# S5 stage output product with the operand roles exchanged: four groups on four PSUM partition blocks, then an evacuation and a transpose back before the GELU

A Trainium2 kernel in raw Bass, reviewed for correctness before it was run.

## The reference

~~~python
import math
import jax
import jax.numpy as jnp
from jax import lax
import numpy as np
D_MODEL = 2048
BATCH = 1
SEQ = 256
DEPTH = 1
CTX_LEN = 256
GRID_W = 64
EPS = 1e-6
F32 = jnp.float32
S5_WIDTH = D_MODEL // 2
S5_GROUP = 16
S5_GROUPS = S5_WIDTH // S5_GROUP
S5_STATE = 64
SCAN_CHUNK = 128
LRU_WIDTH = D_MODEL // 2
LRU_HEADS = 16
LRU_BLOCK = LRU_WIDTH // LRU_HEADS
LRU_C = 8.0
CONV_W = 4
CONV_PAD_LO = (CONV_W - 1) // 2
CONV_PAD_HI = CONV_W - 1 - CONV_PAD_LO
N_KEYS = 128
N_EXPERTS = N_KEYS * N_KEYS
PEER_HEADS = 8
PEER_TOPK = 16
PEER_DKEY = 256
PEER_HALF = PEER_DKEY // 2
TOKEN_BLOCK = 128
IN_WIDTH = S5_WIDTH + 2 * LRU_WIDTH + 2 * D_MODEL
kernel_name = 'hybrid_s5_rglru_peer_dit'
def rmsnorm(t, g):
    tf = t.astype(F32)
    y = tf * lax.rsqrt(jnp.mean(tf * tf, axis=-1, keepdims=True) + EPS)
    return (y * g.astype(F32)).astype(t.dtype)
def modulate(t, shift, scale):
    return t * (1 + scale) + shift
def flip_seq(t, rev):
    return jnp.flip(t, axis=1) if rev else t
def linear_combine(e1, e2):
    a1, b1 = e1
    a2, b2 = e2
    return a1 * a2, a2 * b1 + b2
def to_colmajor(t, rows):
    bsz, _, w = t.shape
    return t.reshape(bsz, rows, GRID_W, w).transpose(0, 2, 1, 3)
def from_colmajor(t):
    bsz, gw, rows, w = t.shape
    return t.transpose(0, 2, 1, 3).reshape(bsz, rows * gw, w)
def dwconv(t, w, b):
    out = lax.conv_general_dilated(t, w[:, None, :], window_strides=(1,),
                                   padding=[(CONV_PAD_LO, CONV_PAD_HI)],
                                   dimension_numbers=('NWC', 'WIO', 'NWC'),
                                   feature_group_count=t.shape[-1])
    return out + b
def s5_scan(u, h0, a_bar, b_bar, c_mat, with_output):
    bsz, length = u.shape[0], u.shape[1]
    n_chunks = length // SCAN_CHUNK
    u_chunks = u.reshape(bsz, n_chunks, SCAN_CHUNK, S5_GROUPS, S5_GROUP).swapaxes(0, 1)
    a_seq = jnp.broadcast_to(a_bar, (bsz, SCAN_CHUNK, S5_GROUPS, S5_STATE))
    def step(h, u_blk):
        bu = jnp.einsum('btgh,gph->btgp', u_blk.astype(jnp.complex64), b_bar)
        bu = bu.at[:, 0].add(a_bar * h)
        _, hs = lax.associative_scan(linear_combine, (a_seq, bu), axis=1)
        y = jnp.einsum('btgp,ghp->btgh', hs, c_mat).real if with_output else None
        return hs[:, -1], y
    h_last, y = lax.scan(step, h0, u_chunks)
    if with_output:
        y = y.swapaxes(0, 1).reshape(bsz, length, S5_GROUPS, S5_GROUP)
    return y, h_last
def s5_mixer(u_lat, u_ctx, need_ctx, a_re, a_im, log_dt, b_re, b_im, c_re, c_im, d_skip, w_glu):
    dtype = u_lat.dtype
    bsz = u_lat.shape[0]
    ul = u_lat.astype(F32).reshape(bsz, -1, S5_GROUPS, S5_GROUP)
    uc = u_ctx.astype(F32).reshape(bsz, -1, S5_GROUPS, S5_GROUP)
    d_g = d_skip.astype(F32).reshape(S5_GROUPS, S5_GROUP)
    y_lat = d_g * ul
    y_ctx = d_g * uc if need_ctx else None
    for d in range(2):
        rev = d == 1
        lam = lax.complex(a_re[d].astype(F32), a_im[d].astype(F32))
        dt = jnp.exp(log_dt[d].astype(F32))[:, None]
        a_bar = jnp.exp(lam * dt)
        b_bar = ((a_bar - 1.0) / lam)[..., None] * lax.complex(b_re[d].astype(F32), b_im[d].astype(F32))
        c_mat = lax.complex(c_re[d].astype(F32), c_im[d].astype(F32))
        h0 = jnp.zeros((bsz, S5_GROUPS, S5_STATE), jnp.complex64)
        yc, hc = s5_scan(flip_seq(uc, rev), h0, a_bar, b_bar, c_mat, need_ctx)
        yl, _ = s5_scan(flip_seq(ul, rev), hc, a_bar, b_bar, c_mat, True)
        y_lat = y_lat + flip_seq(yl, rev)
        if need_ctx:
            y_ctx = y_ctx + flip_seq(yc, rev)
    def glu(y):
        z = jax.nn.gelu(y.reshape(y.shape[0], y.shape[1], S5_WIDTH).astype(dtype))
        return z * jax.nn.sigmoid(z @ w_glu)
    return glu(y_lat), (glu(y_ctx) if need_ctx else None)
def rglru_scan(x, h0, lam, w_r, b_r, w_i, b_i):
    xb = x.reshape(x.shape[0], x.shape[1], LRU_HEADS, LRU_BLOCK)
    r = jax.nn.sigmoid(jnp.einsum('blhi,hij->blhj', xb, w_r.astype(F32)).reshape(x.shape) + b_r.astype(F32))
    i = jax.nn.sigmoid(jnp.einsum('blhi,hij->blhj', xb, w_i.astype(F32)).reshape(x.shape) + b_i.astype(F32))
    log_a = -LRU_C * r * jax.nn.softplus(-lam.astype(F32))
    a = jnp.exp(log_a)
    bx = jnp.sqrt(-jnp.expm1(2.0 * log_a)) * (i * x)
    bx = bx.at[:, 0].add(a[:, 0] * h0)
    _, h = lax.associative_scan(linear_combine, (a, bx), axis=1)
    return h, h[:, -1]
def lru_mixer(v_lat, v_ctx, rows, need_ctx, conv_w, conv_b, lam, w_r, b_r, w_i, b_i):
    dtype = v_lat.dtype
    bsz, length, width = v_lat.shape
    vl = to_colmajor(v_lat, rows).reshape(bsz * GRID_W, rows, width)
    xl = dwconv(vl, conv_w, conv_b).reshape(bsz, length, width).astype(F32)
    xc = dwconv(v_ctx, conv_w, conv_b).astype(F32)
    ys_lat = []
    ys_ctx = []
    for d in range(2):
        rev = d == 1
        h0 = jnp.zeros((bsz, width), F32)
        hc, hc_last = rglru_scan(flip_seq(xc, rev), h0, lam[d], w_r[d], b_r[d], w_i[d], b_i[d])
        hl, _ = rglru_scan(flip_seq(xl, rev), hc_last, lam[d], w_r[d], b_r[d], w_i[d], b_i[d])
        ys_lat.append(flip_seq(hl, rev))
        if need_ctx:
            ys_ctx.append(flip_seq(hc, rev))
    y_lat = from_colmajor((ys_lat[0] + ys_lat[1]).reshape(bsz, GRID_W, rows, width))
    y_ctx = (ys_ctx[0] + ys_ctx[1]).astype(dtype) if need_ctx else None
    return y_lat.astype(dtype), y_ctx
def mixer_block(n_lat, n_ctx, rows, need_ctx, w_in, s5_a_re, s5_a_im, s5_log_dt, s5_b_re, s5_b_im,
                s5_c_re, s5_c_im, s5_d, s5_w_glu, lru_conv_w, lru_conv_b, lru_lambda, lru_w_r, lru_b_r,
                lru_w_i, lru_b_i, w_proj_a, w_proj_b, w_out):
    o_v = S5_WIDTH
    o_g = o_v + LRU_WIDTH
    o_ga = o_g + LRU_WIDTH
    o_gb = o_ga + D_MODEL
    z_lat = n_lat @ w_in
    z_ctx = n_ctx @ (w_in if need_ctx else w_in[:, :o_g])
    ya_lat, ya_ctx = s5_mixer(z_lat[..., :o_v], z_ctx[..., :o_v], need_ctx, s5_a_re, s5_a_im, s5_log_dt,
                              s5_b_re, s5_b_im, s5_c_re, s5_c_im, s5_d, s5_w_glu)
    yb_lat, yb_ctx = lru_mixer(z_lat[..., o_v:o_g], z_ctx[..., o_v:o_g], rows, need_ctx, lru_conv_w,
                               lru_conv_b, lru_lambda, lru_w_r, lru_b_r, lru_w_i, lru_b_i)
    def merge(z, ya, yb):
        yb = yb * jax.nn.gelu(z[..., o_g:o_ga])
        m = jax.nn.sigmoid(z[..., o_ga:o_gb]) * (ya @ w_proj_a) + jax.nn.sigmoid(z[..., o_gb:]) * (yb @ w_proj_b)
        return m @ w_out
    out_lat = merge(z_lat, ya_lat, yb_lat)
    out_ctx = merge(z_ctx, ya_ctx, yb_ctx) if need_ctx else None
    return out_lat, out_ctx
def peer_ffn(t, w_query, sub_keys, expert_u, expert_v):
    shape = t.shape
    tokens = t.reshape(-1, TOKEN_BLOCK, D_MODEL)
    sk = sub_keys.astype(F32)
    kk = PEER_TOPK * PEER_TOPK
    def block(xb):
        q = (xb @ w_query).astype(F32).reshape(TOKEN_BLOCK, PEER_HEADS, 2, PEER_HALF)
        s = jnp.einsum('thsc,snc->thsn', q, sk)
        sv, si = lax.top_k(s, PEER_TOPK)
        cand = (sv[:, :, 0, :, None] + sv[:, :, 1, None, :]).reshape(TOKEN_BLOCK, PEER_HEADS, kk)
        cand_idx = (si[:, :, 0, :, None] * N_KEYS + si[:, :, 1, None, :]).reshape(TOKEN_BLOCK, PEER_HEADS, kk)
        top_s, top_pos = lax.top_k(cand, PEER_TOPK)
        e_idx = jnp.take_along_axis(cand_idx, top_pos, axis=-1)
        g = jax.nn.softmax(top_s, axis=-1)
        u = expert_u[e_idx]
        v = expert_v[e_idx]
        act = jax.nn.gelu(jnp.einsum('td,thkd->thk', xb, u).astype(F32))
        return jnp.einsum('thk,thkd->td', (g * act).astype(t.dtype), v)
    return lax.map(block, tokens).reshape(shape)
def setup_inputs(seed: int = 0) -> dict:
    key = jax.random.key(seed)
    k = jax.random.split(key, 40)
    def nrm(i, shape, scale):
        return jax.random.normal(k[i], shape, F32) * scale
    lam_im = jnp.broadcast_to(math.pi * jnp.arange(S5_STATE, dtype=F32), (DEPTH, 2, S5_GROUPS, S5_STATE))
    a_pow = jax.random.uniform(k[20], (DEPTH, 2, LRU_WIDTH), F32, minval=0.9, maxval=0.999)
    a_base = a_pow ** (1.0 / LRU_C)
    return {
        'x': nrm(0, (BATCH, SEQ, D_MODEL), 1.0),
        'c': nrm(1, (BATCH, D_MODEL), 1.0),
        'ctx': nrm(2, (BATCH, CTX_LEN, D_MODEL), 1.0),
        'c_ctx': nrm(3, (D_MODEL,), 1.0),
        'w_ada': nrm(4, (DEPTH, D_MODEL, 6 * D_MODEL), 0.5 * D_MODEL ** -0.5),
        'b_ada': nrm(5, (DEPTH, 6 * D_MODEL), 0.01),
        'g_norm1': 1.0 + nrm(6, (DEPTH, D_MODEL), 0.02),
        'w_in': nrm(7, (DEPTH, D_MODEL, IN_WIDTH), D_MODEL ** -0.5),
        's5_a_re': -0.5 + nrm(8, (DEPTH, 2, S5_GROUPS, S5_STATE), 0.01),
        's5_a_im': lam_im + nrm(9, (DEPTH, 2, S5_GROUPS, S5_STATE), 0.01),
        's5_log_dt': jax.random.uniform(k[10], (DEPTH, 2, S5_GROUPS), F32, minval=math.log(0.001), maxval=math.log(0.1)),
        's5_b_re': nrm(11, (DEPTH, 2, S5_GROUPS, S5_STATE, S5_GROUP), (2 * S5_GROUP) ** -0.5),
        's5_b_im': nrm(12, (DEPTH, 2, S5_GROUPS, S5_STATE, S5_GROUP), (2 * S5_GROUP) ** -0.5),
        's5_c_re': nrm(13, (DEPTH, 2, S5_GROUPS, S5_GROUP, S5_STATE), (2 * S5_STATE) ** -0.5),
        's5_c_im': nrm(14, (DEPTH, 2, S5_GROUPS, S5_GROUP, S5_STATE), (2 * S5_STATE) ** -0.5),
        's5_d': nrm(15, (DEPTH, S5_WIDTH), 1.0),
        's5_w_glu': nrm(16, (DEPTH, S5_WIDTH, S5_WIDTH), S5_WIDTH ** -0.5),
        'lru_conv_w': nrm(17, (DEPTH, CONV_W, LRU_WIDTH), CONV_W ** -0.5),
        'lru_conv_b': nrm(18, (DEPTH, LRU_WIDTH), 0.01),
        'lru_lambda': jnp.log(a_base) - jnp.log1p(-a_base),
        'lru_w_r': nrm(21, (DEPTH, 2, LRU_HEADS, LRU_BLOCK, LRU_BLOCK), LRU_BLOCK ** -0.5),
        'lru_b_r': nrm(22, (DEPTH, 2, LRU_WIDTH), 0.01),
        'lru_w_i': nrm(23, (DEPTH, 2, LRU_HEADS, LRU_BLOCK, LRU_BLOCK), LRU_BLOCK ** -0.5),
        'lru_b_i': nrm(24, (DEPTH, 2, LRU_WIDTH), 0.01),
        'w_proj_a': nrm(25, (DEPTH, S5_WIDTH, D_MODEL), S5_WIDTH ** -0.5),
        'w_proj_b': nrm(26, (DEPTH, LRU_WIDTH, D_MODEL), LRU_WIDTH ** -0.5),
        'w_out': nrm(27, (DEPTH, D_MODEL, D_MODEL), D_MODEL ** -0.5),
        'g_norm2': 1.0 + nrm(28, (DEPTH, D_MODEL), 0.02),
        'peer_w_query': nrm(29, (DEPTH, D_MODEL, PEER_HEADS * PEER_DKEY), D_MODEL ** -0.5),
        'peer_sub_keys': nrm(30, (DEPTH, 2, N_KEYS, PEER_HALF), PEER_HALF ** -0.5),
        'peer_u': nrm(31, (DEPTH, N_EXPERTS, D_MODEL), D_MODEL ** -0.5),
        'peer_v': nrm(32, (DEPTH, N_EXPERTS, D_MODEL), PEER_HEADS ** -0.5),
        'g_final': 1.0 + nrm(33, (D_MODEL,), 0.02),
    }
def reference(x, c, ctx, c_ctx, w_ada, b_ada, g_norm1, w_in, s5_a_re, s5_a_im, s5_log_dt, s5_b_re,
              s5_b_im, s5_c_re, s5_c_im, s5_d, s5_w_glu, lru_conv_w, lru_conv_b, lru_lambda, lru_w_r,
              lru_b_r, lru_w_i, lru_b_i, w_proj_a, w_proj_b, w_out, g_norm2, peer_w_query, peer_sub_keys,
              peer_u, peer_v, g_final):
    rows = x.shape[1] // GRID_W
    sc_lat = jax.nn.silu(c)
    sc_ctx = jax.nn.silu(c_ctx)
    h_lat = x
    h_ctx = ctx
    for layer in range(DEPTH):
        need_ctx = layer < DEPTH - 1
        mod_l = jnp.split((sc_lat @ w_ada[layer] + b_ada[layer])[:, None, :], 6, axis=-1)
        mod_c = jnp.split((sc_ctx @ w_ada[layer] + b_ada[layer])[None, None, :], 6, axis=-1)
        n_lat = modulate(rmsnorm(h_lat, g_norm1[layer]), mod_l[0], mod_l[1])
        n_ctx = modulate(rmsnorm(h_ctx, g_norm1[layer]), mod_c[0], mod_c[1])
        mix_lat, mix_ctx = mixer_block(
            n_lat, n_ctx, rows, need_ctx, w_in[layer], s5_a_re[layer], s5_a_im[layer], s5_log_dt[layer],
            s5_b_re[layer], s5_b_im[layer], s5_c_re[layer], s5_c_im[layer], s5_d[layer], s5_w_glu[layer],
            lru_conv_w[layer], lru_conv_b[layer], lru_lambda[layer], lru_w_r[layer], lru_b_r[layer],
            lru_w_i[layer], lru_b_i[layer], w_proj_a[layer], w_proj_b[layer], w_out[layer])
        h_lat = h_lat + mod_l[2] * mix_lat
        f_lat = modulate(rmsnorm(h_lat, g_norm2[layer]), mod_l[3], mod_l[4])
        h_lat = h_lat + mod_l[5] * peer_ffn(f_lat, peer_w_query[layer], peer_sub_keys[layer], peer_u[layer], peer_v[layer])
        if need_ctx:
            h_ctx = h_ctx + mod_c[2] * mix_ctx
            f_ctx = modulate(rmsnorm(h_ctx, g_norm2[layer]), mod_c[3], mod_c[4])
            h_ctx = h_ctx + mod_c[5] * peer_ffn(f_ctx, peer_w_query[layer], peer_sub_keys[layer], peer_u[layer], peer_v[layer])
    return rmsnorm(h_lat, g_final)
_drawn_inputs = setup_inputs
def setup_inputs(seed=0):
    import zlib
    import numpy as np
    out = dict(_drawn_inputs(seed))
    spreads = {}
    factors = {'b_ada': 3.473,
     'g_norm1': 7.246,
     's5_a_re': 64.0,
     's5_a_im': 58.64,
     's5_log_dt': 62.936,
     's5_b_re': 64.0,
     's5_b_im': 64.0,
     's5_c_re': 64.0,
     's5_c_im': 64.0,
     'lru_conv_b': 4.253,
     'lru_b_r': 50.435,
     'lru_b_i': 43.03,
     'g_norm2': 48.543,
     'g_final': 8.246}
    for name, (base, spread) in spreads.items():
        noise = np.random.default_rng([zlib.crc32(name.encode()), seed]).standard_normal(out[name].shape)
        drawn = base * np.exp(spread * noise) if base else spread * noise
        out[name] = jnp.asarray(drawn.astype(out[name].dtype))
    for name, factor in factors.items():
        out[name] = (out[name] * factor).astype(out[name].dtype)
    return out
~~~

## The kernel before

This version passed the check below.

Parts that the change does not touch are left out, as marked.

~~~python
from contextlib import ExitStack
import numpy as np
import concourse.bass as bass
from concourse import mybir
F32 = mybir.dt.float32
U32 = mybir.dt.uint32
ALU = mybir.AluOpType
ACT = mybir.ActivationFunctionType
AX = mybir.AxisListType
P = 128
D = 2048
T = 256
KD = D // P
W = D // 2
KW = W // P
GRID_W = 64
ROWS = T // GRID_W
EPS = 1e-6
LRU_C = 8.0
CONV = 4
G, H, N, Q = 64, 16, 64, 8
NC = 2 * T // Q
NL = T // Q
GS = 4
NSTAGE = G // GS
NLAG = 2 * Q - 1
COLS = 256
FIRST_CHUNKS = (1, 0)
LATE_CHUNKS = (2, 3, 4, 5)
UK = 8
RING = 5
NKEYS, HEADS, TOPK = 128, 8, 16
NV, NDIAG = 5, 6
EARLY_HEADS = 5
# ... lines 35 to 37 left out
PI = float(np.nextafter(np.float32(np.pi), np.float32(0)))
MAGIC = 1.5 * 2 ** 23
LOWEST = -3.0e38
def build(nc, t):
    ctx = ExitStack()
    with ctx:
        def sb(name, shape, dt=F32, stack=ctx):
            return stack.enter_context(nc.sbuf_tensor(name, shape, dt))[(slice(None),) * len(shape)]
        def sem(name):
            return ctx.enter_context(nc.semaphore(name))
        gates_dram = nc.dram_tensor("gates_dram", (2 * KD, P, T), F32, kind="Internal").ap()
        mods_dram = nc.dram_tensor("mods_dram", (2, 6 * D), F32, kind="Internal").ap()
        u_dram = nc.dram_tensor("u_dram", (KW, P, Q, NC), F32, kind="Internal").ap()
        y_dram = nc.dram_tensor("y_dram", (Q, H, G, NL), F32, kind="Internal").ap()
        w_ring = sb("w_ring", [P, RING, UK, COLS])
        ident = sb("ident", [P, P])
        mT = sb("mT", [P, KD, T])
        w_in = t["w_in"].rearrange("a (k p) n -> a p k n", p=P)[0]
# ... lines 56 to 84 left out
        wide = [W // COLS + c for c in range(W // COLS)] + list(range(W // COLS))
        after_wide = [2 * W // COLS + c for c in range(W // COLS)] + [3 * W // COLS + s for s in range(NSTAGE)]
        pairs = wide + after_wide
        turn = (2, 0, 1)
# ... lines 89 to 114 left out
        NFIN = D // COLS
# ... lines 116 to 131 left out
        def unit(pe, u):
            pe.wait_ge(w_in_sem[units[u][1]], 16 * units[u][3])
            return w_ring[:, units[u][1]]
        mixer(nc, t, ctx, sem, w_ring, ident, mT, units, load_unit, unit, (ada_at, pair_at, glu_at, fin_at),
              acc_full, acc_free, unit_done, ada_used, fin_full, fin_used, mods_dram, u_dram, y_dram, gates_dram)
        peer(nc, t, sem, w_ring, ident, mT, units, load_unit, unit, unit_done,
             out_full, out_used, q_full, q_used, mods_dram)
def row_view(slot):
    return slot.rearrange("p k n -> p (k n)")
def stepper(eng, s):
    count = {}
    def link(ins, signal=None):
        x = s if signal is None else signal
        count[id(x)] = count.get(id(x), 0) + 1
        ins.then_inc(x, 1)
        eng.wait_ge(x, count[id(x)])
    return link
def mixer(nc, t, ctx, sem, w_ring, ident, mT, units, load_unit, unit, places, acc_full, acc_free, unit_done,
          ada_used, fin_full, fin_used, mods_dram, u_dram, y_dram, gates_dram):
    ada_at, pair_at, glu_at, fin_at = places
    with ExitStack() as st:
        def sb(name, shape, dt=F32):
            return st.enter_context(nc.sbuf_tensor(name, shape, dt))[(slice(None),) * len(shape)]
        ps = st.enter_context(nc.psum_tensor("ps", [P, 8, 512], F32))[:, :, :]
# ... lines 156 to 173 left out
        U = nT[:, :, 0:T].rearrange("p k (g c) -> p k g c", g=GS)
# ... lines 175 to 194 left out
        pw = big[:, 12560:12560 + 2 * 9 * G].rearrange("p (r g j) -> p r g j", r=2, g=G)
        o = [0]
        def take(n):
            o[0] += n
            return big[:, o[0] - n:o[0]]
        vraw = take(2 * 512).rearrange("p (b n) -> p b n", b=2)
        xc = take(4 * 512).rearrange("p (b n) -> p b n", b=4)
        rt = take(6 * 512).rearrange("p (b d n) -> p b d n", b=3, d=2)
        ig = take(6 * 512).rearrange("p (b d n) -> p b d n", b=3, d=2)
        ag = take(6 * 512).rearrange("p (b d n) -> p b d n", b=3, d=2)
        ltmp = take(2 * 512).rearrange("p (d n) -> p d n", d=2)
        o[0] = 0
        M = take(3 * 2 * GS * Q * H).rearrange("p (b r g n h) -> p b r g n h", b=3, r=2, g=GS, n=Q)
        Mt = take(GS * Q * H).rearrange("p (g n h) -> p g n h", g=GS, n=Q)
        PB = take(2 * GS * P).rearrange("p (r g s h) -> p r g s h", r=2, g=GS, s=Q)
        PBt = take(GS * P).rearrange("p (g s h) -> p g s h", g=GS, s=Q)
        PT = take(2 * 2 * GS * P).rearrange("p (b r g n) -> p b r g n", b=2, r=2, g=GS)
        kst = take(GS * NLAG * H).rearrange("p (g n h) -> p g n h", g=GS, n=NLAG)
        Tz = take(2 * GS * P).rearrange("p (b g n) -> p b g n", b=2, g=GS)
        rot = take(2 * 2 * GS * NC).rearrange("p (b x g c) -> p b x g c", b=2, x=2, g=GS)
        rtmp = take(GS * NC).rearrange("p (g c) -> p g c", g=GS)
        Ssb = take(2 * GS * NC).rearrange("p (r g c) -> p r g c", r=2, g=GS)
        Sr = take(2 * GS * NC).rearrange("p (r g c) -> p r g c", r=2, g=GS)
        St = take(2 * GS * NC).rearrange("p (r g c) -> p r g c", r=2, g=GS)
        Rt = take(2 * 2 * GS * NC).rearrange("p (b r g c) -> p b r g c", b=2, r=2, g=GS)
        Hs = take(2 * 2 * GS * NL).rearrange("p (b r g c) -> p b r g c", b=2, r=2, g=GS)
        ysb = take(2 * GS * NL).rearrange("p (b g c) -> p b g c", b=2, g=GS)
        assert o[0] <= 14656, o
        o[0] = 0
        z5 = mT[:, KW:KD, :].rearrange("p k (s c) -> p k s c", s=Q)
        sg = take(2 * T).rearrange("p (b n) -> p b n", b=2)
        ya = take(KW * T).rearrange("p (k n) -> p k n", k=KW)
        yb = take(KW * T).rearrange("p (k n) -> p k n", k=KW)
        sgate = take(2 * 2 * 512).rearrange("p (b x n) -> p b x n", b=2, x=2)
        mt2 = take(2 * 512).rearrange("p (x n) -> p x n", x=2)
        id0, id_ready = sem("id0"), sem("id_ready")
        x_in = [sem(f"x_in{i}") for i in range(4)]
        crow_in, rows_in, s5_in, b_in = sem("crow_in"), sem("rows_in"), sem("s5_in"), sem("b_in")
        bd_zero, bd_in = sem("bd_zero"), sem("bd_in")
        silu_sig, silu_done, tr_setup, cols_done = sem("silu_sig"), sem("silu_done"), sem("tr_setup"), sem("cols_done")
        tr_s5, s5cols = sem("tr_s5"), sem("s5cols")
        ss_done, ms_done, rstd_done, xn_done = sem("ss_done"), sem("ms_done"), sem("rstd_done"), sem("xn_done")
        dt_done, re_done, tanh_done, th_done, sin_done = (sem("dt_done"), sem("re_done"), sem("tanh_done"),
                                                           sem("th_done"), sem("sin_done"))
        mod_free, sel_done, nt_raw = sem("mod_free"), sem("sel_done"), sem("nt_raw")
        bb_ready, kz_full, kz_done = sem("bb_ready"), sem("kz_full"), sem("kz_done")
        gst_out, sgate_in = [sem("gst_out0"), sem("gst_out1")], [sem("sgate_in0"), sem("sgate_in1")]
        gt_done = sem("gt_done")
        labs, lexp, sp_done = sem("labs"), sem("lexp"), sem("sp_done")
        mods_out = [sem("mods_out0"), sem("mods_out1")]
        mrow_in, norm_ready, scol_zero = sem("mrow_in"), sem("norm_ready"), sem("scol_zero")
        nt_tr, nt_ctx, nt_lat = sem("nt_tr"), sem("nt_ctx"), sem("nt_lat")
        conv_done, g_full, g_sig, et_done, q_ready, sq_done, lru_done = (
            sem("conv_done"), sem("g_full"), sem("g_sig"), sem("et_done"), sem("q_ready"), sem("sq_done"),
            sem("lru_done"))
        u_out, u_in, zu_free = sem("u_out"), sem("u_in"), sem("zu_free")
        m_done, pb_done, k_full, x_full, pt_done = (sem("m_done"), sem("pb_done"), sem("k_full"),
                                                    sem("x_full"), sem("pt_done"))
        t_in = [sem("t_in0"), sem("t_in1")]
        s_full, ssb_done, h_done, y_full, ysb_done = (sem("s_full"), sem("ssb_done"), sem("h_done"), sem("y_full"),
                                                       sem("ysb_done"))
        y_out, z5_in = [sem("y_out0"), sem("y_out1")], sem("z5_in")
        s5_setup, ssb_read = sem("s5_setup"), sem("ssb_read")
        k_copied, mi_done, rot_done = sem("k_copied"), sem("mi_done"), sem("rot_done")
        gg_done, yb_done, sg_done, ya_done, sgate_done = (sem("gg_done"), sem("yb_done"), sem("sg_done"),
                                                          sem("ya_done"), sem("sgate_done"))
        dve, act_s, pool_s = sem("dve_step"), sem("act_step"), sem("pool_step")
        block = st.enter_context(nc.Block())
        V0, U0, G0 = 0, 8, 16
        S0 = G0 + KW
        L0 = S0 + 2 * NSTAGE
        STAGE_UNITS = pair_at[S0 // 2][0]
        NUNITS_HERE = fin_at[-1] + 1
        NFIRST, NLATE = len(FIRST_CHUNKS), len(LATE_CHUNKS)
        def toeplitz(sp, s):
            sp.wait_ge(k_copied, 3 * s + 3)
            if s >= 2:
                sp.wait_ge(y_full, s - 1)
            kv = kst.rearrange("p g n h -> p g (n h)")
            for i in range(Q):
                sp.dma_start(Tz[i * H:(i + 1) * H, s % 2], kv[0:H, :, (Q - 1 - i) * H:(2 * Q - 1 - i) * H])\
                  .then_inc(t_in[s % 2], 16)
        @block.sync
        def _(sp):
            crow_v = crow[:, :]
            sp.dma_start(crow_v[0:KD], t["c"].rearrange("a (k p) -> (a k) p", p=P)).then_inc(crow_in, 16)
            sp.dma_start(crow_v[KD:2 * KD], t["c_ctx"].rearrange("(k p) -> k p", p=P)).then_inc(crow_in, 16)
            for u in range(RING):
                load_unit(sp, u)
# ... lines 284 to 290 left out
            for u in range(RING, NUNITS_HERE + RING):
                s, x = divmod(u - STAGE_UNITS, 2)
                if x == 1 and 3 <= s < NSTAGE + 3:
                    toeplitz(sp, s - 3)
                load_unit(sp, u)
        @block.gpsimd
        def _(pool):
            link = stepper(pool, pool_s)
            pool.memset(ident[:], 0.0).then_inc(id0, 1)
            pool.wait_ge(id0, 1)
            pool.affine_select(out=ident[:], in_=ident[:], compare_op=ALU.not_equal, fill=1.0, base=0,
                               pattern=[[-1, P]], channel_multiplier=1).then_inc(id_ready, 1)
            for r, name in enumerate(("s5_a_re", "s5_a_im")):
# ... lines 304 to 357 left out
            def imaginary_product(s):
                if s >= 3:
                    pool.wait_ge(y_full, s - 2)
                g = slice(s * GS, (s + 1) * GS)
                pool.tensor_tensor(M[:, s % 3, 1], pwq[:, 0, g, :].unsqueeze(3).to_broadcast([P, GS, Q, H]),
                                   Cc[:, 1, g, :].unsqueeze(2).to_broadcast([P, GS, Q, H]), ALU.mult)\
                    .then_inc(mi_done, 1)
            def rotations(s):
# ... lines 366 to 369 left out
                A_ = [ea[:, r, g, :].unsqueeze(3).to_broadcast(sh) for r in range(2)]
                B_ = [eb[:, r, g, :].unsqueeze(2).to_broadcast(sh) for r in range(2)]
# ... lines 372 to 378 left out
                for r in range(2):
                    ins = pool.tensor_tensor(Rt[:, s % 2, r], notfirst[:].unsqueeze(1).to_broadcast([P, GS, NC]),
                                             sm[:, 11, g].unsqueeze(2).to_broadcast([P, GS, NC]), ALU.mult)
                    if r == 0:
                        link(ins)
                    else:
                        ins.then_inc(rot_done, 1)
                        pool.wait_ge(rot_done, s + 1)
# ... lines 387 to 393 left out
            def store_y(s):
                pool.wait_ge(ysb_done, s + 1)
                pool.dma_start(y_dram[:, :, s * GS:(s + 1) * GS, :].rearrange("s h g c -> (s h) g c"),
                               ysb[:, s % 2]).then_inc(y_out[s % 2], 16)
            imaginary_product(0)
            build_pb(0)
            for s in range(NSTAGE + 2):
                if s + 1 < NSTAGE:
                    imaginary_product(s + 1)
                if s < NSTAGE:
                    rotations(s)
                if 1 <= s <= NSTAGE:
                    store_gates(s - 1)
                if s >= 2:
                    store_y(s - 2)
                if s + 1 < NSTAGE:
                    build_pb(s + 1)
            for i in range(2):
                pool.wait_ge(gst_out[i], 16 * NSTAGE // 2)
                pool.wait_ge(mods_out[i], 16 * NLATE // 2)
            pool.wait_ge(acc_free, L0)
# ... lines 415 to 422 left out
        def _(act):
            link = stepper(act, act_s)
            for i in range(4):
                src = (t["ctx"] if i < 2 else t["x"])[0, (i % 2) * P:(i % 2 + 1) * P, :]
                act.dma_start(xt[i], src).then_inc(x_in[i], 16)
            act.wait_ge(crow_in, 32)
# ... lines 429 to 445 left out
            for i in range(4):
                act.activation(xt[i], xt[i], ACT.Copy, scale=xss[:, 4 + i:5 + i]).then_inc(xn_done, 1)
            def first_rows(q):
                act.wait_ge(ada_used, KD * (q + 1))
                act.activation(part[:, q], ps[:, q, :], ACT.Copy).then_inc(mod_free, 1)
            first_rows(0)
            for k in range(KD):
                act.wait_ge(nt_tr, k + 1)
                act.activation(nT[:, k, :], ps[:, 2 + k % 4, :], ACT.Copy).then_inc(nt_raw, 1)
            first_rows(1)
            act.wait_ge(norm_ready, 1)
# ... lines 457 to 460 left out
            def late_rows(q):
                act.wait_ge(ada_used, KD * (NFIRST + q + 1))
                if q >= 2:
                    act.wait_ge(mods_out[q % 2], 16 * (q // 2))
                act.activation(mod_rows[:, q % 2], ps[:, 6 + q % 2, :], ACT.Copy).then_inc(mod_free, 1)
            def gates(k):
                b = k % 3
# ... lines 468 to 486 left out
            for i in range(2 * KW):
                if i and i % 4 == 0:
                    late_rows(i // 4 - 1)
                act.wait_ge(acc_full, V0 + i + 1)
                if i < KW:
                    if i >= 2:
                        act.wait_ge(conv_done, i - 1)
                    link(act.activation(vraw[:, i % 2, 0:T], ps[:, i % 2, 0:T], ACT.Copy))
                    act.activation(vraw[:, i % 2, T:2 * T].rearrange("p (w r) -> p w r", r=ROWS),
                                   ps[:, i % 2, T:2 * T].rearrange("p (r w) -> p w r", w=GRID_W), ACT.Copy)\
                        .then_inc(acc_free, 1)
                else:
                    k = i - KW
                    if k >= 2:
                        act.wait_ge(u_out, 16 * (k - 1))
                    act.activation(zu[:, k % 2], ps[:, i % 2, :].rearrange("p (c s) -> p s c", s=Q), ACT.Copy)\
                        .then_inc(acc_free, 1)
                if 1 <= i <= KW:
# ... lines 505 to 508 left out
            def evac_pt(s):
                act.wait_ge(x_full, s + 1)
                if s >= 2:
                    act.wait_ge(s_full, s - 1)
                act.activation(PT[:, s % 2].rearrange("p r g n -> p r (g n)"), ps[:, 4:6, :], ACT.Copy)\
                    .then_inc(pt_done, 1)
            def evac_kst(s):
                act.wait_ge(k_full, 2 * s + 2)
                if s >= 1:
                    act.wait_ge(t_in[(s - 1) % 2], 16 * Q * ((s - 1) // 2 + 1))
                for x in range(2):
                    act.activation(kst[0:H, :, Q * x:Q * x + Q - 1, :],
                                   ps[0:H, 2 + x, 0:GS * (Q - 1) * H].rearrange("p (g n h) -> p g n h", g=GS, h=H),
                                   ACT.Copy).then_inc(k_copied, 1)
                if s == 0:
                    act.wait_ge(kz_done, 2)
                act.activation(kst[0:H, :, Q - 1, :], kzero[:, s * GS:(s + 1) * GS, :], ACT.Copy).then_inc(k_copied, 1)
            def evac_s(s):
                act.wait_ge(s_full, s + 1)
                if s >= 1:
                    act.wait_ge(ssb_read, s)
                v = ps[:, 6, :].rearrange("p (x c) -> p x c", c=NC)
                o_ = Ssb.rearrange("p r g c -> p (r g) c")
                act.activation(o_[0:N], v[0:N], ACT.Copy).then_inc(ssb_done, 1)
                for h_ in range(2):
                    c = slice(h_ * NL, (h_ + 1) * NL)
                    act.activation(o_[N:P, :, c], v[N:P, :, c][:, :, ::-1], ACT.Copy).then_inc(ssb_done, 1)
            def evac_y(s):
                act.wait_ge(y_full, s + 1)
                if s >= 2:
                    act.wait_ge(y_out[s % 2], 16 * (s // 2))
                act.activation(ysb[:, s % 2].rearrange("p g c -> p (g c)"), ps[:, 7, 0:GS * NL], ACT.Gelu_apprx_tanh)\
                    .then_inc(ysb_done, 1)
            for k in range(KW):
                act.wait_ge(acc_full, G0 + k + 1)
                if k >= 2:
                    act.wait_ge(yb_done, k - 1)
                else:
                    act.wait_ge(mods_out[k], 16 * NLATE // 2)
                act.activation(gst[:, k % 2, 0], ps[:, k % 2, 0:T], ACT.Gelu_apprx_tanh).then_inc(acc_free, 1)
            def gate(s, j):
                a = S0 + 2 * s + j
                act.wait_ge(acc_full, a + 1)
                if s == 0:
                    act.wait_ge(yb_done, KW)
                if s >= 2:
                    act.wait_ge(gst_out[s % 2], 16 * (s // 2))
                act.activation(gst[:, s % 2, j], ps[:, a % 2, 0:T], ACT.Sigmoid).then_inc(acc_free, 1)
            def load_z5(k):
                for i in range(2):
                    act.wait_ge(y_out[i], 16 * (k + 1))
                for g in range(8):
                    act.dma_start(z5[g * H:(g + 1) * H, k], y_dram[:, :, k * 8 + g, :].rearrange("s h c -> h s c"))\
                        .then_inc(z5_in, 16)
            for s in range(NSTAGE + 1):
                if s >= 5 and s % 2 == 1:
                    load_z5((s - 5) // 2)
                if s < NSTAGE:
                    gate(s, 0)
                    evac_pt(s)
                    evac_kst(s)
                    gate(s, 1)
                if 1 <= s <= NSTAGE:
                    evac_y(s - 1)
                if s < NSTAGE:
                    evac_s(s)
            load_z5(KW - 2)
            load_z5(KW - 1)
            act.wait_ge(h_done, NSTAGE * 4)
            for k in range(KW):
                act.wait_ge(acc_full, L0 + k + 1)
                if k >= 2:
                    act.wait_ge(ya_done, k - 1)
                act.activation(sg[:, k % 2], ps[:, k % 2, 0:T], ACT.Sigmoid).then_inc(acc_free, 1)
        @block.vector
        def _(v):
            link = stepper(v, dve)
            v.memset(notfirst[:], 1.0).then_inc(dve, 1)
            link_base = [1]
            v.wait_ge(dve, 1)
            def step(ins):
                link_base[0] += 1
                ins.then_inc(dve, 1)
                v.wait_ge(dve, link_base[0])
            tt, tsc, stt = v.tensor_tensor, v.tensor_scalar, v.scalar_tensor_tensor
            step(v.memset(notfirst[:, 0:1], 0.0))
            v.memset(scol[:], 0.0).then_inc(scol_zero, 1)
            v.wait_ge(scol_zero, 1)
            v.wait_ge(silu_sig, 1)
            tt(crow[:], crow[:], crow_sig, ALU.mult).then_inc(silu_done, 1)
            v.wait_ge(tr_setup, 1)
            v.tensor_copy(scol[:, :, 0:2], ps[:, 2, 0:32].rearrange("p (j k) -> p k j", j=2)).then_inc(cols_done, 1)
            v.wait_ge(tr_setup, 3)
            step(v.tensor_copy(pcol[:], ps[:, 2, 32:120]))
# ... lines 603 to 624 left out
            DT, AR, AI, RE, IM, TH, RED, SN, SH = 1, 2, 3, 4, 5, 6, 7, 8, 9
# ... lines 626 to 630 left out
            for b in range(4):
                tsc(Cc[:, b // 2, (b % 2) * 32:(b % 2) * 32 + 32, :].rearrange("p g h -> p (g h)"),
                    ps[:, 4 + b, :], -1.0 if b >= 2 else 1.0, None, ALU.mult).then_inc(s5_setup, 1)
            v.wait_ge(s5_setup, 4)
            v.wait_ge(dt_done, 1)
# ... lines 636 to 722 left out
            def conv(k):
# ... lines 724 to 730 left out
                for j in (0, 2, 3):
# ... lines 732 to 736 left out
                    if j < 3:
                        step(ins)
                    else:
                        ins.then_inc(conv_done, 1)
                        v.wait_ge(conv_done, k + 1)
# ... lines 742 to 783 left out
            def build_m(s):
# ... lines 785 to 787 left out
                if s >= 3:
                    v.wait_ge(y_full, s - 2)
                step(tt(M[:, b, 0], pr, c_r, ALU.mult))
                step(tt(Mt, pi, c_i, ALU.mult))
# ... lines 792 to 796 left out
            def state_scan(s):
                v.wait_ge(ssb_done, 3 * s + 3)
                v.wait_ge(rot_done, s + 1)
                for r, x in ((0, Sr), (1, St)):
                    ins = tt(x, Ssb, rot[:, s % 2, r:r + 1].to_broadcast([P, 2, GS, NC]), ALU.mult)
                    if r == 0:
                        step(ins)
                    else:
                        ins.then_inc(ssb_read, 1)
                        v.wait_ge(ssb_read, s + 1)
# ... lines 807 to 809 left out
                step(v.tensor_tensor_scan(fl(St), fl(Rt[:, s % 2]), fl(Sr), 0.0, ALU.mult, ALU.add))
                c = slice(NL - 1, 2 * NL - 1)
                gc = Sr[:, :, :, 0:NL]
                gs = Sr[:, :, :, NL:2 * NL]
                step(tt(gc, St[:, :, :, c], rot[:, s % 2, 0:1, :, c].to_broadcast([P, 2, GS, NL]), ALU.mult))
                step(tt(gs, St[:, :, :, c], rot[:, s % 2, 1:2, :, c].to_broadcast([P, 2, GS, NL]), ALU.mult))
                if s >= 2:
                    v.wait_ge(y_full, s - 1)
                for lo, hi, d in ((0, N, 1), (N, P, -1)):
                    h_ = Hs[lo:hi, s % 2]
                    tt(h_[:, 0, :, ::d], gc[lo:hi, 0], gs[lo:hi, 1], ALU.subtract).then_inc(h_done, 1)
                    tt(h_[:, 1, :, ::d], gc[lo:hi, 1], gs[lo:hi, 0], ALU.add).then_inc(h_done, 1)
# ... lines 822 to 830 left out
            build_m(0)
            for s in range(NSTAGE + 1):
                if s >= 1:
                    state_scan(s - 1)
                if s + 1 < NSTAGE:
                    build_m(s + 1)
            v.wait_ge(acc_full, L0 + 1)
# ... lines 838 to 852 left out
        def _(pe):
            pe.wait_ge(id_ready, 1)
            pe.wait_ge(silu_done, 1)
            pe.transpose(ps[:, 2, 0:32], crow[:], ident[0:32, 0:32]).then_inc(tr_setup, 1)
            pe.wait_ge(cols_done, 1)
            def free(a):
# ... lines 859 to 869 left out
            def late_units():
                q, k = divmod(ada_n[0] - NFIRST * KD, KD)
                if k == 0 and q >= 2:
                    pe.wait_ge(mod_free, NFIRST + q - 1)
                ada_unit(6 + q % 2)
            def mod_columns(q):
                pe.wait_ge(mod_free, q + 1)
                for i in range(4):
                    last = pe.matmul(ps[:, 7 - q, 8 * i:8 * i + 8].rearrange("p (j r) -> p j r", j=4),
                                     part[:, q, i * P:(i + 1) * P],
                                     ident.rearrange("p (j c) -> p j c", j=4)[:, :, 0:2], start=True, stop=True)
                last.then_inc(sel_done, 1)
            def columns(a, lo, hi, beside=None):
                w = [unit(pe, u) for u in pair_at[a // 2]]
                for j in range(2):
                    free(a + j)
                    for k in range(KD):
# ... lines 887 to 889 left out
                        last = pe.matmul(ps[:, (a + j) % 2, 0:hi - lo], w[k // UK][:, k % UK, j * P:(j + 1) * P],
                                         nT[:, k, lo:hi], start=(k == 0), stop=(k == KD - 1))
                        if j == 1 and k == UK - 1:
                            last.then_inc(unit_done, 1)
                        elif k == KD - 1:
                            last.then_inc(acc_full, 1)
                        if beside is not None and k % 4 == 3:
                            beside()
                    yield
# ... lines 899 to 909 left out
            pe.wait_ge(rows_in, 16 * 5)
            pe.transpose(ps[:, 2, 32:120], prow[:], ident[0:88, 0:88]).then_inc(tr_setup, 1)
            pe.wait_ge(mrow_in, 16 * 2)
            pe.transpose(ps[:, 2, 128:176], mrow[:], ident[0:48, 0:48]).then_inc(tr_setup, 1)
            for k in range(4, 6):
                ada_unit(0)
            pe.wait_ge(s5_in, 16 * 9)
            for r in range(2):
                pe.transpose(ps[:, 3, r * G:(r + 1) * G], anat[:, r], ident[0:G, 0:G])
            pe.transpose(ps[0:H, 3, 2 * G:3 * G], dnat, ident[0:G, 0:G]).then_inc(tr_s5, 1)
            for r in range(2):
                for k in range(KW):
                    last = pe.transpose(ps[:, 4 + 2 * r + k // 4, (k % 4) * P:(k % 4 + 1) * P], cnat[:, r, k], ident[:])
            last.then_inc(tr_s5, 1)
            for k in range(6, KD):
# ... lines 925 to 927 left out
            for k in range(KD):
                if k >= 4:
                    pe.wait_ge(nt_raw, k - 3)
                for i in range(4):
                    last = pe.transpose(ps[:, 2 + k % 4, i * P:(i + 1) * P], xt[i][:, k * P:(k + 1) * P], ident[:])
                last.then_inc(nt_tr, 1)
            mod_columns(0)
# ... lines 935 to 937 left out
            def gates(k):
                pe.wait_ge(conv_done, k + 1)
                if k >= 1:
                    pe.wait_ge(g_sig, 4 * k)
                else:
                    pe.wait_ge(bd_in, 16 * 8)
                for i in range(4):
                    pe.matmul(ps[:, 2 + i, :], (bd, bd2)[i // 2][:, k, i % 2, :], xc[:, k % 4], start=True, stop=True)\
                        .then_inc(g_full, 1)
            i = 0
# ... lines 948 to 956 left out
            def s5_params(s):
                b = s % 3
                pe.wait_ge(m_done, s + 1)
                if s >= 1:
                    pe.wait_ge(k_copied, 3 * s)
                else:
                    pe.wait_ge(g_sig, 4 * KW)
                nk = (Q - 1) * H
                for g in range(GS):
                    for r in range(2):
                        for x, part in ((1, slice(0, N)), (0, slice(N, P))):
                            last = pe.matmul(ps[0:H, 2 + x, g * nk:(g + 1) * nk], Bb[part, r, s * GS + g, :],
                                             M[part, b, r, g, 1 - x:Q - x, :].rearrange("p n h -> p (n h)"),
                                             start=(r == 0), stop=(r == 1))
                            if r == 1 and g == GS - 1:
                                last.then_inc(k_full, 1)
                pe.wait_ge(pb_done, s + 1)
                if s >= 1:
                    pe.wait_ge(pt_done, s)
                for r in range(2):
                    for g in range(GS):
                        last = pe.transpose(ps[:, 4 + r, g * P:(g + 1) * P], PB[:, r, g].rearrange("p s h -> p (s h)"),
                                            ident[:])
                last.then_inc(x_full, 1)
            def s5_states(s):
                pe.wait_ge(pt_done, s + 1)
                pe.wait_ge(u_in, 16 * Q * GS)
                if s >= 1:
                    pe.wait_ge(ssb_done, 3 * s)
                for r in range(2):
                    for g in range(GS):
                        last = pe.matmul(ps[:, 6, (r * GS + g) * NC:(r * GS + g + 1) * NC], PT[:, s % 2, r, g, :],
                                         U[:, s, g, :], start=True, stop=True)
                last.then_inc(s_full, 1)
            def s5_out(s):
                b = s % 2
                pe.wait_ge(t_in[b], 16 * Q * (s // 2 + 1))
                pe.wait_ge(h_done, 4 * s + 4)
                if s >= 1:
                    pe.wait_ge(ysb_done, s)
                out = [ps[:, 7, g * NL:(g + 1) * NL] for g in range(GS)]
                for g in range(GS):
                    pe.matmul(out[g], Tz[:, b, g, :], U[:, s, g, NL:2 * NL], start=(g == 0), stop=False,
                              skip_group_check=True)
                    for r in range(2):
                        last = pe.matmul(out[g], M[:, s % 3, r, g].rearrange("p n h -> p (n h)"), Hs[:, b, r, g, :],
                                         start=False, stop=(g == GS - 1 and r == 1), skip_group_check=True)
                last.then_inc(y_full, 1)
            for s in range(NSTAGE + 1):
                if s < NSTAGE:
                    two = columns(S0 + 2 * s, T, 2 * T)
                    next(two)
                    s5_params(s)
                    next(two)
                if s >= 1:
                    s5_out(s - 1)
                if s < NSTAGE:
                    s5_states(s)
            pe.wait_ge(z5_in, 16 * 8 * KW)
            for c in range(KW // 2):
                w = unit(pe, glu_at[c])
                for j in range(2):
                    a = L0 + 2 * c + j
                    free(a)
                    for k in range(KW):
                        last = pe.matmul(ps[:, a % 2, 0:T], w[:, k, j * P:(j + 1) * P],
                                         z5[:, k].rearrange("p s c -> p (s c)"), start=(k == 0), stop=(k == KW - 1))
                    last.then_inc(acc_full, 1)
            pe.wait_ge(acc_free, L0 + KW)
            pe.wait_ge(ysb_done, NSTAGE)
            for c in range(D // COLS):
                if c >= 3:
                    pe.wait_ge(fin_used, 3 * (c - 2))
                if c == 0:
                    pe.wait_ge(ya_done, KW)
                    pe.wait_ge(yb_done, KW + 1)
                for x, y in enumerate((ya, yb)):
                    w = unit(pe, fin_at[2 * c + x])
                    for j in range(2):
                        for k in range(KW):
                            last = pe.matmul(ps[:, 2 + 2 * (c % 3) + x, j * T:(j + 1) * T], w[:, k, j * P:(j + 1) * P],
                                             y[:, k], start=(k == 0), stop=(k == KW - 1))
                    last.then_inc(fin_full, 1)
def peer(nc, t, sem, w_ring, ident, mT, units, load_unit, unit, unit_done, out_full, out_used, q_full, q_used,
         mods_dram):
    first = len(units) - 2 * 2 * (D // COLS)
    NCH = D // COLS
    NI = 2 * HEADS
    K = TOPK
    with ExitStack() as st:
        def sb(name, shape, dt=F32):
            return st.enter_context(nc.sbuf_tensor(name, shape, dt))[(slice(None),) * len(shape)]
        ps = st.enter_context(nc.psum_tensor("ps2", [P, 8, 512], F32))[:, :, :]
# ... lines 1050 to 1117 left out
        def _(pool):
# ... lines 1119 to 1126 left out
            pool.iota(iota16[:], pattern=[[1, K]], base=0, channel_multiplier=0,
                      allow_small_or_imprecise_dtypes=True).then_inc(iota_ready, 1)
            def gather(i, j, table, ring, landed, used):
                m = i * K + j
# ... lines 1131 to 1146 left out
        def _(act):
# ... lines 1148 to 1156 left out
            for k in range(KD // 2):
# ... lines 1158 to 1160 left out
                act.activation(fT[:, 2 * k:2 * k + 2, :].rearrange("p k n -> p (k n)"), ps[:, 2 + k % 2, :],
                               ACT.Copy).then_inc(ft_done, 1)
            def query_out(c):
                act.wait_ge(q_full, c + 1)
                if c >= 1:
                    act.wait_ge(sc_full, c)
                act.activation(qT.rearrange("p j n -> p (j n)"), ps[:, 4 + c % 2, :], ACT.Copy).then_inc(q_used, 1)
                act.wait_ge(sc_full, c + 1)
                act.activation(scores[:, :, 2 * c:2 * c + 2, :], ps[:, 6 + c % 2, :]
                               .rearrange("p (i j n) -> p i j n", i=2, j=2), ACT.Copy).then_inc(sc_done, 1)
            def exps(i):
                act.wait_ge(top_ready, i + 1)
# ... lines 1173 to 1185 left out
            for i in range(NI):
                if i + 1 < NI:
                    exps(i + 1)
                act.wait_ge(dots_done, i + 1)
                act.activation(gel[:, i % 2], hd[:, i % 2], ACT.Gelu_apprx_tanh).then_inc(gel_done, 1)
                if i == HEADS + 2:
                    final_squares(0)
# ... lines 1193 to 1195 left out
                for j in range(K):
                    m = i * K + j
                    if j == K // 2 and EARLY_HEADS + i < HEADS:
                        query_out(EARLY_HEADS + i)
                    if m >= NDIAG:
                        act.wait_ge(v_used, m - NDIAG + 1)
                    act.activation(diag[:, m % NDIAG], ident[:], ACT.Copy, scale=wgt[:, i % 2, j:j + 1])\
                        .then_inc(diag_done, 1)
            final_squares(1)
# ... lines 1205 to 1393 left out
_INS = ['x', 'c', 'ctx', 'c_ctx', 'w_ada', 'b_ada', 'g_norm1', 'w_in', 's5_a_re', 's5_a_im', 's5_log_dt', 's5_b_re',
# ... lines 1395 to 1397 left out
def kernel(**inputs):
# ... lines 1399 to 1402 left out
    for name in _INS:
        a = np.ascontiguousarray(inputs[name])
        arrays[f"in_{name}"] = a
        aps[name] = nc.dram_tensor(f"in_{name}", a.shape, mybir.dt.from_np(a.dtype), kind="ExternalInput").ap()
    aps["out"] = nc.dram_tensor("out_0", (1, T, D), F32, kind="ExternalOutput").ap()
# ... lines 1408 to 1411 left out
~~~

## The change

The S5 output of a stage was twelve matmuls with 128-column weights and only 32 moving columns each. The new version makes the 32-column operands (`U`, `Hs`) stationary and streams the 128-column `Tz` and `M`, so the four groups land in four 32-partition blocks of bank 7 and occupy four column tiles of the array. ScalarE copies the [(g c), (n h)] result to `yT`, TensorE transposes it into the next 128 columns of the bank, and the GELU reads it there in the old layout. The state evacuation `evac_s` is placed between the two ScalarE steps so that the transpose's round trip is hidden.

~~~diff
--- before.py
+++ after.py
@@ -218,8 +218,9 @@
         St = take(2 * GS * NC).rearrange("p (r g c) -> p r g c", r=2, g=GS)
         Rt = take(2 * 2 * GS * NC).rearrange("p (b r g c) -> p b r g c", b=2, r=2, g=GS)
         Hs = take(2 * 2 * GS * NL).rearrange("p (b r g c) -> p b r g c", b=2, r=2, g=GS)
         ysb = take(2 * GS * NL).rearrange("p (b g c) -> p b g c", b=2, g=GS)
+        yT = take(P)
         assert o[0] <= 14656, o
         o[0] = 0
         z5 = mT[:, KW:KD, :].rearrange("p k (s c) -> p k s c", s=Q)
         sg = take(2 * T).rearrange("p (b n) -> p b n", b=2)
@@ -252,8 +253,9 @@
                                                     sem("x_full"), sem("pt_done"))
         t_in = [sem("t_in0"), sem("t_in1")]
         s_full, ssb_done, h_done, y_full, ysb_done = (sem("s_full"), sem("ssb_done"), sem("h_done"), sem("y_full"),
                                                        sem("ysb_done"))
+        yt_done, y_tr = sem("yt_done"), sem("y_tr")
         y_out, z5_in = [sem("y_out0"), sem("y_out1")], sem("z5_in")
         s5_setup, ssb_read = sem("s5_setup"), sem("ssb_read")
         k_copied, mi_done, rot_done = sem("k_copied"), sem("mi_done"), sem("rot_done")
         gg_done, yb_done, sg_done, ya_done, sgate_done = (sem("gg_done"), sem("yb_done"), sem("sg_done"),
@@ -532,13 +534,18 @@
                 act.activation(o_[0:N], v[0:N], ACT.Copy).then_inc(ssb_done, 1)
                 for h_ in range(2):
                     c = slice(h_ * NL, (h_ + 1) * NL)
                     act.activation(o_[N:P, :, c], v[N:P, :, c][:, :, ::-1], ACT.Copy).then_inc(ssb_done, 1)
+            def evac_yt(s):
+                act.wait_ge(y_full, s + 1)
+                if s >= 1:
+                    act.wait_ge(y_tr, s)
+                act.activation(yT, ps[:, 7, 0:P], ACT.Copy).then_inc(yt_done, 1)
             def evac_y(s):
-                act.wait_ge(y_full, s + 1)
+                act.wait_ge(y_tr, s + 1)
                 if s >= 2:
                     act.wait_ge(y_out[s % 2], 16 * (s // 2))
-                act.activation(ysb[:, s % 2].rearrange("p g c -> p (g c)"), ps[:, 7, 0:GS * NL], ACT.Gelu_apprx_tanh)\
+                act.activation(ysb[:, s % 2].rearrange("p g c -> p (g c)"), ps[:, 7, P:2 * P], ACT.Gelu_apprx_tanh)\
                     .then_inc(ysb_done, 1)
             for k in range(KW):
                 act.wait_ge(acc_full, G0 + k + 1)
                 if k >= 2:
@@ -567,12 +574,14 @@
                     gate(s, 0)
                     evac_pt(s)
                     evac_kst(s)
                     gate(s, 1)
-                if 1 <= s <= NSTAGE:
-                    evac_y(s - 1)
+                if s >= 1:
+                    evac_yt(s - 1)
                 if s < NSTAGE:
                     evac_s(s)
+                if s >= 1:
+                    evac_y(s - 1)
             load_z5(KW - 2)
             load_z5(KW - 1)
             act.wait_ge(h_done, NSTAGE * 4)
             for k in range(KW):
@@ -993,16 +1002,20 @@
                 pe.wait_ge(t_in[b], 16 * Q * (s // 2 + 1))
                 pe.wait_ge(h_done, 4 * s + 4)
                 if s >= 1:
                     pe.wait_ge(ysb_done, s)
-                out = [ps[:, 7, g * NL:(g + 1) * NL] for g in range(GS)]
-                for g in range(GS):
-                    pe.matmul(out[g], Tz[:, b, g, :], U[:, s, g, NL:2 * NL], start=(g == 0), stop=False,
-                              skip_group_check=True)
-                    for r in range(2):
-                        last = pe.matmul(out[g], M[:, s % 3, r, g].rearrange("p n h -> p (n h)"), Hs[:, b, r, g, :],
-                                         start=False, stop=(g == GS - 1 and r == 1), skip_group_check=True)
+                for n in range(3):
+                    for g in range(GS):
+                        out = ps[g * NL:(g + 1) * NL, 7, 0:P]
+                        if n == 0:
+                            last = pe.matmul(out, U[:, s, g, NL:2 * NL], Tz[:, b, g, :], start=True, stop=False)
+                        else:
+                            last = pe.matmul(out, Hs[:, b, n - 1, g, :], M[:, s % 3, n - 1, g]
+                                             .rearrange("p n h -> p (n h)"), start=False, stop=(n == 2))
                 last.then_inc(y_full, 1)
+            def s5_out_rows(s):
+                pe.wait_ge(yt_done, s + 1)
+                pe.transpose(ps[:, 7, P:2 * P], yT, ident[:]).then_inc(y_tr, 1)
             for s in range(NSTAGE + 1):
                 if s < NSTAGE:
                     two = columns(S0 + 2 * s, T, 2 * T)
                     next(two)
@@ -1011,8 +1024,10 @@
                 if s >= 1:
                     s5_out(s - 1)
                 if s < NSTAGE:
                     s5_states(s)
+                if s >= 1:
+                    s5_out_rows(s - 1)
             pe.wait_ge(z5_in, 16 * 8 * KW)
             for c in range(KW // 2):
                 w = unit(pe, glu_at[c])
                 for j in range(2):
~~~

## The check

The check is the build for the chip, then a run in the instruction-level simulator with its race detector on. The run must end, and the outputs must be finite and agree with the reference within bounds. The ways it can end:

A. it passes
B. a data race: two accesses to the same memory (SBUF, PSUM or DRAM) that nothing orders, a PSUM bank conflict among them
C. a semaphore race: a wait that different increments can meet, or an increment or clear that is not ordered with a wait and can change what the wait sees
D. deadlock or hang: instructions wait on each other for ever, whether the build finds the cycle, the simulator stops, or the run times out
E. NaN or inf turns up in an output or on the way
F. wrong values: finite, but they differ from the reference by more than the check allows
G. a read of memory that was never written or still holds another tile's data, or an access out of bounds
H. the build refuses the kernel: no space, an operand or instruction that the hardware rules do not allow, or a check of the builder such as low-precision accumulation
I. the chip stops the program with an error

## The review, before the run

**Algebra and shapes.** Q=8, T=256, NL=32, GS=4, so `ps[g * NL:(g + 1) * NL, 7, 0:P]` covers partitions 0, 32, 64 and 96, each 32 rows by 128 columns. The old product was `Tz.T @ U` plus `M.T @ Hs`. The new one is `U.T @ Tz` plus `Hs.T @ M`, which is its transpose. Contraction stays at 128 partitions. The transpose of `yT` gives [(n h), (g c)], which is what `ysb` and `store_y` expect. All operands stay fp32, so the numerics are essentially unchanged.

**SBUF space.** The `take` calls sum to 13760 through `ysb`, so `yT` occupies 13760..13888, below 14656. `pw` ends at 12560+1152=13712, so it does not overlap. Other views of `big` are out of sight, and the assert shows only that the `take` calls of this layout stay within 14656.

**Accumulation bits.** Each group opens with `start=True` in its own 32-partition quadrant of bank 7. The Trainium skill's PSUM page says zero regions are per bank and quadrant, and that groups in different quadrants are independent. Interleaving n outside g is therefore sound. M is exactly 32, so no inactive rows are involved. `skip_group_check` was dropped; a checker that tracked whole banks would object to four open groups.

**Bank 7 ordering.**
- PE `s5_out(s)` writes columns 0:128, then signals `y_full`.
- ACT `evac_yt` waits `y_full >= s+1`, reads, and signals `yt_done`.
- PE transposes after `yt_done >= s+1` and signals `y_tr`.
- ACT `evac_y` waits `y_tr >= s+1` and signals `ysb_done`.
- The next `s5_out` waits `ysb_done >= s`.

No PE write meets an ACT read there. Between them, `s5_states` uses bank 6. The final products reuse bank 7 only after `ysb_done >= NSTAGE`.

**`yT` reuse.** `evac_yt(s)` waits `y_tr >= s`, so the previous transpose has finished reading. There is one increment per stage on each new semaphore, 16 in all, each from one engine.

**Deadlock.** The PE order in iteration s is `s5_out(s-1)`, `s5_states(s)`, `s5_out_rows(s-1)`. The ACT order is `evac_yt(s-1)`, `evac_s(s)`, `evac_y(s-1)`. Each wait is met by an earlier step of the other engine. `s5_out(s-1)` needs `ysb_done >= s-1`, from ACT iteration s-1. `evac_s(s)` needs `ssb_read >= s`, from `state_scan(s-1)`, which depends on iteration s-1. Iteration 16 runs `evac_yt(15)`, the transpose and `evac_y(15)`. `load_z5` still asks for stores of earlier stages only.

**`y_full` consumers.** `toeplitz`, `build_m`, `imaginary_product` and `state_scan` use `y_full` to reuse `Tz`, `M` and `Hs`. The increment is still on the last matmul that reads them.

**Doubtful places.**
1. The fourth group writes at partition 96, with no explicit tile position. The visible older code uses row start 64 (`Bb[part]`) but never a PSUM output start above 0. The skill's TensorE page lists 0/32/64/96 as valid and takes the column tile from the output's start partition. A builder that infers only 0/32/64 would refuse it.
2. Only the g=3 matmul carries `y_full`, though four column tiles can overlap. `s5_params` signals `k_full` once per row tile. The skill says matmuls complete in program order, so one increment on the last should cover all four. A detector that orders only within a tile would report a race against `evac_yt`.

The place deserving the least trust is the output slice at partition 96, followed by the single increment over four tiles. The rules in hand allow both, and every other suspicion is closed by a wait.

A 0.48, B 0.13, C 0.01, D 0.03, E 0.01, F 0.04, G 0.03, H 0.25, I 0.02.

Forecast: A

## The result

The version passed the check. It also gave the right result on a Trainium2 chip.

## An earlier try

An earlier version of this change failed with a data race:

~~~text
PsumBankConflict: PSUM bank conflict (core 0): PE WRITE(ps) and the earlier Activation READ(ps) both use PSUM bank 7, partitions 0-31, and nothing orders them: the earlier instruction is Activation instruction #189 and engine PE is only synchronized with Activation instructions through #188. Two engines may not access one 2048-byte PSUM bank within the same 32-partition quadrant at the same time, reads included and whether or not their bytes overlap (here partitions 0-127 on Activation and 0-31 on PE): the bank is one single-ported RAM per partition and the hardware does not arbitrate. On trn2 the NEFF runs to completion and NRT reports TRAINIUM_NC_ERROR_TYPE_PSUM_COLLISION (NRT_EXEC_COMPLETED_WITH_ERR, code 1004), a colliding read can return corrupted data and a colliding Activation or DVE write is mostly dropped; measured for every pairing of a PE write, an Activation read or write and a DVE read or write in one block, clean across quadrants and across banks. Order the two with a semaphore wait, or put them on different banks. (neuron-cc's scheduler fences such pairs, in a pass concourse does not run; Tile serializes the accesses to each PSUM bank.)
[cut]
~~~

From that version to this one:

~~~diff
--- before.py
+++ after.py
@@ -996,32 +996,30 @@
                     for g in range(GS):
                         last = pe.matmul(ps[:, 6, (r * GS + g) * NC:(r * GS + g + 1) * NC], PT[:, s % 2, r, g, :],
                                          U[:, s, g, :], start=True, stop=True)
                 last.then_inc(s_full, 1)
             def s5_out(s):
                 b = s % 2
                 pe.wait_ge(t_in[b], 16 * Q * (s // 2 + 1))
                 pe.wait_ge(h_done, 4 * s + 4)
                 if s >= 1:
-                    pe.wait_ge(yt_done, s)
+                    pe.wait_ge(ysb_done, s)
                 for n in range(3):
                     for g in range(GS):
                         out = ps[g * NL:(g + 1) * NL, 7, 0:P]
                         if n == 0:
                             last = pe.matmul(out, U[:, s, g, NL:2 * NL], Tz[:, b, g, :], start=True, stop=False)
                         else:
                             last = pe.matmul(out, Hs[:, b, n - 1, g, :], M[:, s % 3, n - 1, g]
                                              .rearrange("p n h -> p (n h)"), start=False, stop=(n == 2))
                 last.then_inc(y_full, 1)
             def s5_out_rows(s):
                 pe.wait_ge(yt_done, s + 1)
-                if s >= 1:
-                    pe.wait_ge(ysb_done, s)
                 pe.transpose(ps[:, 7, P:2 * P], yT, ident[:]).then_inc(y_tr, 1)
             for s in range(NSTAGE + 1):
                 if s < NSTAGE:
                     two = columns(S0 + 2 * s, T, 2 * T)
                     next(two)
                     s5_params(s)
                     next(two)
                 if s >= 1:
                     s5_out(s - 1)
~~~

## Why

The version passes the check and gives the right result on the chip. The earlier try points to the riskiest place.

**PSUM bank 7, partial product against the GELU read.** In one stage, PE writes columns 0:128 of bank 7, ACT copies them to `yT`, PE transposes into columns 128:256, and ACT reads those for the GELU. The next `s5_out` starts again at column 0. Its bytes do not overlap the GELU's, but the tool's rule is about a bank and a 32-partition quadrant, "whether or not their bytes overlap". What orders the two is `pe.wait_ge(ysb_done, s)` in front of the first matmul.

The earlier try had `pe.wait_ge(yt_done, s)` there and the `ysb_done` wait only before the transpose. The ACT code was the same, since the diff between the two touches only PE. In trip s, ACT runs `evac_yt(s - 1)`, `evac_s(s)`, `evac_y(s - 1)`. On PE, `s5_out(s)` waited on `h_done`, which follows `state_scan(s)` and hence `ssb_done` from `evac_s(s)`. PE was thus ordered behind ACT through the last copy of `evac_s(s)`. The next activation, the GELU in `evac_y(s - 1)`, was not covered. That fits a message saying PE is synchronized only through the activation just before the reader. The instruction numbers are not counted out here. The reported PE write on partitions 0-31 fits the g=0 matmul.

Moving the wait forward is enough. `ysb_done >= s` also implies that `evac_yt(s - 1)` is over, because ACT runs it earlier and `evac_y` waits on the transpose that follows it.

**Within one stage.** The transpose waits `yt_done >= s + 1`, so it cannot meet the `evac_yt` read. `evac_y` waits `y_tr >= s + 1`, so it cannot read before or during the transpose. `evac_yt` waits `y_full >= s + 1`, which sits on the last of the twelve matmuls.

**Counts.** NSTAGE is 64/4 = 16. `s5_out`, `s5_out_rows`, `evac_yt` and `evac_y` each run for `s - 1` = 0..15 in a loop of 17 trips. If `s5_out_rows` were limited to `s < NSTAGE`, `y_tr` would stop at 15. `evac_y(15)` would wait for ever, and PE would wait on `z5_in` behind it (not run).

**Four open accumulation groups.** Each group owns 32 full partitions, `ps[g * NL:(g + 1) * NL, 7, 0:P]` with NL = 32, so each `start=True` clears bits in its own quadrant only. The old code put all groups on the same quadrants, ran them one after another and used `start=(g == 0)`. Keeping that condition here would leave quadrants 1 to 3 without a reset at the start of their groups (not run). Blocks of 16 rows laid end to end would put two groups in one quadrant and break the separation (not run).

**Buffers.** The `take` sizes put `yT` at 13760..13888, past `pw`, which ends at 13712, and under the assert's 14656. Reuse of `yT` is covered by `y_tr >= s`. `Tz`, `M` and `Hs` are released by `y_full`, which is still on the last matmul of the stage.

**Not settled.** No run shows whether the extra copy and transpose make the kernel faster. No run removes `y_tr >= s` in `evac_yt`, which looks redundant because ACT already waited for it in `evac_y`. The code by which the builder chooses the column tile at partition 96 is not printed. The pass and the chip result show only that it accepts this slice and computes it correctly.

## On a chip

A right result on a Trainium2 chip is reported, so the partition-96 output and the four open groups hold there too; this rests on that report, which does not say how many runs were made. Speed on the chip is left open, and nothing shown measures it. The tool message says a bank collision lets the NEFF finish with code 1004 and possibly corrupted data, so the ordering argument should rest on the waits in the code more than on one good output.

## The review in hindsight

The forecast was right. The deciding step is the bank 7 list, which follows the accesses by bank across both column ranges and ends with "The next `s5_out` waits `ysb_done >= s`." That is the very wait whose late placement made the earlier try fail.

One point is left thin, though the wait in this version closes it. The review calls "the output slice at partition 96, followed by the single increment over four tiles" the place of least trust and gives H 0.25. The earlier try failed over the `ysb_done` wait, which got one line in the bank 7 list. The review did not say why `yt_done` would be too weak there: `s5_out` writes columns 0:128 while the GELU reads 128:256, so a check by bytes would find nothing. The code shows it: `evac_y(s - 1)` is the ACT step right after `evac_s(s)`, and `h_done` orders PE only up to `evac_s(s)`.

The doubts over partition 96 and the single increment were fair to raise. The review answered both from its rules, and the run agreed.

## What to carry to other kernels

When a second use is added to a PSUM bank, list every engine that touches the bank and order them by bank and quadrant, even where the columns are disjoint. For each new write, ask which is the last access to that bank, read or write, on each other engine, and check that a wait that implies that access is over stands before the first write, not just before the write that reuses the same bytes. Where accumulation groups are open together in one bank and each uses `start=True`, check that no two of them write in the same 32-partition quadrant.
